# A change to a kernel

A Trainium2 kernel in raw Bass. Each change is traced through the code before it is run; then its result is given, and at the end why.

## The inputs

From the reference program:

~~~python
D_MODEL = 1024
BATCH = 1
SEQ = 256
DEPTH = 4
N_MIXERS = 3
N_A_LAYERS = (DEPTH + 2) // 3
N_B_LAYERS = (DEPTH + 1) // 3
N_C_LAYERS = DEPTH // 3
RMS_EPS = 1e-6
A_EXPAND = 128
A_HEADS = D_MODEL // A_EXPAND
A_HEAD_V = D_MODEL // A_HEADS
A_CHUNK = 64
B_HEAD_DIM = 128
B_HEADS = D_MODEL // B_HEAD_DIM
B_BLOCK = 256
B_TOPK = 3
B_QUERY_BLOCK = 128
REL_BUCKETS = 32
REL_MAX_DISTANCE = 1024
C_WINDOWS = (2, 4, 8, 16)
C_GROUPS = len(C_WINDOWS)
C_GROUP_DIM = D_MODEL // C_GROUPS
D_FF = 4 * D_MODEL
kernel_name = "hybrid_hgrn2_moba_pool_decoder"
_drawn_inputs = setup_inputs
def setup_inputs(seed: int = 0) -> dict:
    key = jax.random.key(seed)
    ks = jax.random.split(key, 16)
    def nrm(k, shape, fan_in):
        return jax.random.normal(k, shape, jnp.float32) * (fan_in ** -0.5)
    def gain(k, shape, s=0.05):
        return 1.0 + s * jax.random.normal(k, shape, jnp.float32)
    return {
        'x': jax.random.normal(ks[0], (BATCH, SEQ, D_MODEL), jnp.float32),
        'norm_mix': gain(ks[1], (DEPTH, D_MODEL)),
        'norm_mlp': gain(ks[2], (DEPTH, D_MODEL)),
        'norm_final': gain(ks[3], (D_MODEL,)),
        'a_w_in': nrm(ks[4], (N_A_LAYERS, D_MODEL, 4 * D_MODEL), D_MODEL),
        'a_lower_bound': jax.random.normal(ks[5], (N_A_LAYERS, A_HEADS * A_EXPAND), jnp.float32),
        'a_head_norm': gain(ks[6], (N_A_LAYERS, A_HEAD_V)),
        'a_w_out': nrm(ks[7], (N_A_LAYERS, D_MODEL, D_MODEL), D_MODEL),
        'b_w_qkv': nrm(ks[8], (N_B_LAYERS, D_MODEL, 3 * D_MODEL), D_MODEL),
        'b_w_out': nrm(ks[9], (N_B_LAYERS, D_MODEL, D_MODEL), D_MODEL),
        'rel_bias': 0.3 * jax.random.normal(ks[10], (REL_BUCKETS, B_HEADS), jnp.float32),
        'c_w_group': nrm(ks[11], (N_C_LAYERS, C_GROUPS, C_GROUP_DIM, C_GROUP_DIM), C_GROUP_DIM),
        'c_scale': gain(ks[12], (N_C_LAYERS, D_MODEL), 0.1),
        'mlp_w1': nrm(ks[13], (DEPTH, D_MODEL, D_FF), D_MODEL),
        'mlp_w2': nrm(ks[14], (DEPTH, D_FF, D_MODEL), D_FF),
    }
def setup_inputs(seed=0):
    import zlib
    import numpy as np
    out = dict(_drawn_inputs(seed))
    spreads = {}
    factors = {'a_lower_bound': 3.053}
    for name, (base, spread) in spreads.items():
        noise = np.random.default_rng([zlib.crc32(name.encode()), seed]).standard_normal(out[name].shape)
        drawn = base * np.exp(spread * noise) if base else spread * noise
        out[name] = __import__('jax').numpy.asarray(drawn.astype(out[name].dtype))
    for name, factor in factors.items():
        out[name] = (out[name] * factor).astype(out[name].dtype)
    return out
~~~

## The kernel

This version passes the check below. Parts that the changes do not touch are left out, as marked.

~~~python
from contextlib import ExitStack
import numpy as np
import concourse.bass as bass
from concourse import mybir
P = 128
ALU = mybir.AluOpType
ACT = mybir.ActivationFunctionType
AX = mybir.AxisListType
F32 = mybir.dt.float32
F32R = mybir.dt.float32r
U8 = mybir.dt.uint8
SEQ, D, DFF, DEPTH, HEADS, BUCKETS = 256, 1024, 4096, 4, 8, 32
KT = D // P
TT = SEQ // P
CH = 512
# ... lines 16 to 18 left out
LEVELS = [1, 2, 4, 8, 16, 32, 64]
# ... lines 20 to 25 left out
def level_masks():
    s, t = np.arange(P)[:, None], np.arange(P)[None, :]
    out = np.zeros((P, 10, P), np.float32)
    for n, m in enumerate(LEVELS):
# ... lines 30 to 52 left out
class Chain:
    def __init__(self, eng, sem):
        self.eng, self.own, self.counts, self.last = eng, sem, {}, None
    def did(self, ins, sem=None, value=None):
        key = "own" if sem is None else sem.name
        self.counts[key] = self.counts.get(key, 0) + 1 if value is None else value
        ins.then_inc(self.own if sem is None else sem, 1)
        self.last = (self.own if sem is None else sem, self.counts[key])
    def settle(self, back=0):
        if self.last:
            self.eng.wait_ge(self.last[0], self.last[1] - back)
def build_decoder(nc, x, norm_mix, norm_mlp, norm_final, a_w_in, a_lower_bound, a_head_norm, a_w_out,
# ... lines 65 to 73 left out
    for layer in range(DEPTH):
# ... lines 75 to 88 left out
    for layer in range(DEPTH):
# ... lines 90 to 96 left out
    with ctx:
        def sb(name, shape, dt=F32):
            return ctx.enter_context(nc.sbuf_tensor(name, shape, dt))
        def sem(name):
            return ctx.enter_context(nc.semaphore(name))
# ... lines 102 to 108 left out
        arena = sb("arena", [P, 12800])
# ... lines 110 to 149 left out
        gz = [carve(at, 512) for at in (0, 512, 2048, 2560)]
        def halves(flat, at, m, swap, count=4 * P):
            if swap:
                at, step = at + 512, m - 512
            else:
                step = m + 512
            return bass.AP(tensor=flat.tensor, offset=flat.offset + at,
                           ap=[list(flat.ap[0]), [2 * m, count // (2 * m)], [step, 2], [1, m]])
        def totals(quad, m):
            if m == 1:
                return hn_flat, 1024 * quad
            return tree_flat, 1008 * quad + 1024 - 2048 // m
        def other_totals(quad, m, swap):
            flat, at = totals(quad, m)
            tile = 512 // m
            at, step = (at + tile + 1, -(tile + 1)) if swap else (at + 1, tile - 1)
            return bass.AP(tensor=flat.tensor, offset=flat.offset + at,
                           ap=[list(flat.ap[0]), [2, 256 // m], [step, 2], [0, m]])
        def whole_tile(flat, at):
            return bass.AP(tensor=flat.tensor, offset=flat.offset + at, ap=[list(flat.ap[0]), [P, 4], [1, 64]])
        def tile_totals(quad, tile):
            flat, at = totals(quad, 64)
            return bass.AP(tensor=flat.tensor, offset=flat.offset + at + 8 * tile + 1,
                           ap=[list(flat.ap[0]), [2, 4], [0, 64]])
        flat_k, flat_q, flat_qf = carve(0, 2048), carve(2048, 2048), carve(8192, 2048)
        bias_back = hn[:, 0:4, :].rearrange("p a (b x) -> p (a b) x", b=2)
        bias_two = carve(6144, HEADS, SEQ)
        probs = carve(8192, 2, 3 * P)
        pT = carve(9216, HEADS, 3 * P)
        bias_row = arena[0:HEADS, 11776:12800]
        gain_rows = arena[0:90, 12288:12288 + P]
        bucket = arena[0:BUCKETS + 1, 4096:4608]
        yh, yl = (w.rearrange("p (t a) b -> p t (a b)", t=TT) for w in (oh, ol))
        x_tok = carve(0, TT, D)
        y_tok = carve(0, 4, CH)
        x_plain = carve(4096, KT, SEQ)
        final_gain = carve(6144, D)
        gained = carve(7168, TT, CH)
        final_sq = carve(8192, TT, CH)
        final_sums, final_base, final_rstd = (arena[:, at:at + w] for at, w in ((9216, 4), (9220, 2), (9222, 2)))
        o_r_at = [hn_flat[:, 512 * p:512 * p + 512] for p in range(4)]
        hb_pair = ctx.enter_context(nc.psum_tensor("hb", [P, 2, 512], F32))
        hb = [hb_pair[:, i, :] for i in range(2)]
        acc = [ctx.enter_context(nc.psum_tensor(f"acc{i}", [P, 512], F32)) for i in range(4)]
        misc_pair = ctx.enter_context(nc.psum_tensor("misc", [P, 2, 512], F32))
        misc = [misc_pair[:, i, :] for i in range(2)]
        bias_dram = nc.dram_tensor("bias_rows", [HEADS, 4 * SEQ], F32, kind="Internal").ap()
        raw_in = [[sem(f"raw_in{p}{u}") for u in range(2)] for p in range(2)]
        hi_done, lo_done, down_done = sem("hi_done"), sem("lo_done"), sem("down_done")
        bank_ready, bank_free = sem("bank_ready"), sem("bank_free")
        acc_ready, y_sb, back_mm = sem("acc_ready"), sem("y_sb"), sem("back_mm")
        x_ready, sq_ready, sum_ready, ms_mm = sem("x_ready"), sem("sq_ready"), sem("sum_ready"), sem("ms_mm")
        first_sum, unit_free = sem("first_sum"), sem("unit_free")
        half_hi = sem("half_hi")
        pair_sum = sem("pair_sum")
        block_in = [sem(f"block_in{kt}") for kt in range(3)]
        block_hi, block_lo = sem("block_hi"), sem("block_lo")
        rstd_ready, hn_done = sem("rstd_ready"), sem("hn_done")
        xh_done, xl_done, col_mm, col_ready = sem("xh_done"), sem("xl_done"), sem("col_mm"), sem("col_ready")
        low_sb, summed, scaled_done, hh_done, hl_done = (sem("low_sb"), sem("summed"), sem("scaled_done"), sem("hh_done"),
                                                         sem("hl_done"))
        act_chain, dve_chain, pool_chain = sem("act_chain"), sem("dve_chain"), sem("pool_chain")
        const_in, tab_in, masks_loaded, mix_gain_in = (sem("const_in"), sem("tab_in"), sem("masks_loaded"),
                                                       sem("mix_gain_in"))
        x_in = [sem("x_in0"), sem("x_in1")]
        pool_const, gains_T, gains_sb = sem("pool_const"), sem("gains_T"), sem("gains_sb")
# ... lines 216 to 222 stand in the diff
        o_mm, osq_done, oms_mm, ors_done, on_done, oh_done, ol_done = (
            sem("o_mm"), sem("osq_done"), sem("oms_mm"), sem("ors_done"), sem("on_done"), sem("oh_done"),
            sem("ol_done"))
        bias_row_mm, bias_row_sb, bias_out, bias_in, s_read = (
            sem("bias_row_mm"), sem("bias_row_sb"), sem("bias_out"), sem("bias_in"), sem("s_read"))
        s_mm, smax, sexp, sscaled, p_mm, p_sb = (sem("s_mm"), sem("smax"), sem("sexp"), sem("sscaled"),
                                                 sem("p_mm"), sem("p_sb"))
        silu_done = sem("silu_done")
        band_loaded, yh_done, yl_done, pool_mm = sem("band_loaded"), sem("yh_done"), sem("yl_done"), sem("pool_mm")
        x_sums, final_gain_in, sums_done, base_done, final_rstd_done, gained_done, out_half_sb, out_rest_sb, out_dma = (
            sem("x_sums"), sem("final_gain_in"), sem("sums_done"), sem("base_done"), sem("final_rstd_done"),
            sem("gained_done"), sem("out_half_sb"), sem("out_rest_sb"), sem("out_dma"))
        block = ctx.enter_context(nc.Block())
        def w_k(t, g, kt, lo, hi):
            return t[:, g % 2, kt // 4, kt % 4 * CH + lo:kt % 4 * CH + hi]
        def w_b(t, g, kt, f):
            return t[:, g % 2, kt // 2, kt % 2 * D + f * P:kt % 2 * D + (f + 1) * P]
        def mix_norm(layer):
            return 2 * layer
        def direct_sums(n):
            return n in (0, 4, 6)
        def columns(n):
            return n // 2 + 1 - (n > 4)
        def pair_count(n):
            return (0, 4, 6).index(n) + 1
        def gain_col(n, f):
            return (0 if n % 2 == 0 else 32) + 8 * (n // 2) + f
        def free_count(layer):
            return {0: 0, 1: 14, 3: 26}[layer]
        def used(g):
            for layer in range(DEPTH):
                for name in ("in", "out", "mlp"):
                    at = first_group.get(f"{name}{layer}")
                    if at is None or g < at:
                        continue
                    k, b = g - at, first_bank[f"{name}{layer}"]
                    if name == "in" and layer % 3 == 2:
                        found = pool_mm, 4, 0
                    elif name != "mlp":
                        found = bank_ready, b + 2 * k + 2, 0
                    elif k == 2 * NCH - 1:
                        found = acc_ready, 4 * (layer + 1), 0
                    elif k > 1 and k % 2 == 0:
                        found = down_done, (NCH - 1) * layer + k // 2, 2
                    else:
                        found = bank_ready, b + 2 * (k if k < 2 else (k + 1) // 2) + 2, 4
            return found
        def o_count(layer):
            return {0: 0, 1: 4, 3: 8}[layer]
        o_banks = [misc[0], misc[1], acc[2], acc[3]]
        ms_banks = [acc[0], acc[1], acc[0], acc[1]]
        out_banks = [misc[0], misc[1], hb[0], hb[1]]
        pool_banks = [hb[0], hb[1], acc[0], acc[1]]
        def x_of(n):
            return x_plain if n == 2 * DEPTH - 1 else xT
        up_pairs = [misc_pair, hb_pair]
        def ms_bank(n):
            return acc[3] if n % 2 else misc[0]
        def level_after(quarter):
            return quarter - 3 if 3 <= quarter <= 18 else None
        def wait_level_taken(eng, j, level):
            quad, at = divmod(level, 8)
            if at == 7:
                eng.wait_ge(cross_sb, 2 * j + quad + 1)
            else:
                eng.wait_ge(g_read, 14 * j + 7 * quad + at + 1)
        @block.sync
        def _(sp):
# ... lines 291 to 314 left out
            for layer in range(DEPTH):
                for g in range(first_group[f"in{layer}"], first_group[f"mlp{layer}"]):
# ... lines 317 to 327 left out
                    if layer == 1 and g == first_group["in1"] + 3:
                        sp.wait_ge(bias_out, 16)
                        sp.wait_ge(ms_mm, mix_norm(layer) + 1)
                        for to, first in ((bias_two, 2 * SEQ), (bias_back, SEQ - P + 1)):
                            sp.dma_start(to, bass.AP(tensor=bias_dram.tensor, offset=first,
                                                     ap=[[1, P], [4 * SEQ, HEADS], [1, to.shape[2]]])).then_inc(bias_in, 16)
# ... lines 334 to 359 left out
            for t in range(TT):
                for c, there in ((0, out_half_sb), (1, out_rest_sb)):
                    cs = slice(c * CH, (c + 1) * CH)
                    sp.wait_ge(there, t + 1)
# ... lines 364 to 366 left out
        def _(pe):
# ... lines 368 to 615 left out
            for layer in range(DEPTH):
# ... lines 617 to 620 left out
                if layer % 3 == 0:
# ... lines 622 to 637 left out
                    def level_product(level):
# ... lines 639 to 644 left out
                        quad, lev = divmod(level, 8)
                        if lev == 7:
                            pe.wait_ge(k_done, 14 * j + 7 * quad + 7)
                        else:
                            pe.wait_ge(k_sb, 14 * j + 7 * quad + lev + 1)
                        for h in range(4):
                            at = 1024 * quad + h * P
                            if lev == 7:
                                pk, pq = kq[:, quad, 0, h, :], qf[:, quad, 1, h, :]
                            else:
                                pk = pick[lev % 2][:, h * P:(h + 1) * P]
                                pq = halves(flat_qf, at, LEVELS[lev], True, P)
                            mm = pe.matmul(gb[:, h * P:(h + 1) * P], pk, pq, start=True, stop=True)
                        mm.then_inc(g_mm, 1)
                    def diagonal_products(quad):
                        pe.wait_ge(fk_done, 4 * j + 2 * (quad + 1))
# ... lines 661 to 829 left out
        def _(act):
            ch = Chain(act, act_chain)
            act.add_instruction(mybir.InstLoadActFuncSet(name=nc.get_next_instruction_name(), engine=act.engine,
                                                         act_func_set_id=LN_EXP_SET, ins=[], outs=[]))
# ... lines 834 to 880 left out
            def turn(ins):
                ins.then_inc(gate_act, 1)
# ... lines 883 to 886 left out
            for layer in range(DEPTH):
# ... lines 888 to 911 left out
                if layer % 3 == 0:
# ... lines 913 to 917 left out
                    def sigmoids(b):
                        act.wait_ge(f_z, 4 * j + b + 1)
                        z = scratch[b % 2][0].rearrange("p (t x) -> p t x", t=TT)
                        own = [(bank_of(ff, b), -1.0), (bank_of(kq, b), 1.0)]
                        for to, sign in own:
                            ch.did(act.activation(to.rearrange("p t h x -> p t (h x)"), z, ACT.Exp, scale=sign))
                        for to, _ in own:
                            flat = to.rearrange("p t h x -> p t (h x)")
                            ch.settle(1)
                            ch.did(act.activation(flat, flat, ACT.Ln, bias=1.0))
                        for last, (to, _) in enumerate(own):
                            ch.settle(1 - last)
                            if layer == 0:
                                flat = to.rearrange("p t h x -> p t (h x)")
                                ins = act.activation(flat, flat, ACT.Exp, scale=-1.0)
                            else:
                                for h in range(2):
                                    ins = act.activation(to[:, :, h, :], to[:, :, h, :], ACT.Exp, scale=-1.0,
                                                         bias=bounds[:, 1, 2 * b + h:2 * b + h + 1])
                        ins.then_inc(fk_done, 1)
                    def silu(i):
# ... lines 939 to 941 left out
                        to = scratch[i % 2][1]
                        if i < 4:
                            z = bank_of(qq, i).rearrange("p t h x -> p t (h x)")
                            ch.did(act.activation(to.rearrange("p (t x) -> p t x", t=TT), z, ACT.Exp, scale=-1.0))
                        else:
                            ch.did(act.activation(to, gz[i - 4], ACT.Exp, scale=-1.0))
                        ch.settle()
                        ch.did(act.activation(to, to, ACT.Ln, bias=1.0))
                        ch.settle()
                        act.activation(to, to, ACT.Exp, scale=-1.0).then_inc(sig_done, 1)
# ... lines 952 to 962 left out
                    def cross_copy(quad):
                        act.wait_ge(g_mm, 16 * j + 8 * quad + 8)
                        act.wait_ge(att_zero, j + 1)
# ... lines 966 to 984 left out
                    def k_pick(level):
                        quad, lev = divmod(level, 8)
                        if lev == 0:
                            act.wait_ge(fk_done, 4 * j + 2 * quad + 2)
                            if quad:
                                act.wait_ge(g_mm, 16 * j + 7)
                        else:
                            act.wait_ge(k_done, 14 * j + 7 * quad + lev)
                            if lev >= 2:
# ... lines 994 to 996 left out
                        m = LEVELS[lev]
                        act.activation(pick[lev % 2].rearrange("p (a s x) -> p a s x", s=2, x=m),
# ... lines 999 to 1050 left out
                elif layer % 3 == 1:
                    def softmax(h):
                        act.wait_ge(smax, h + 1)
                        for t, cs in ((0, slice(0, P)), (1, slice(P, 3 * P))):
                            k = 2 * (h % 2) + t
                            ins = act.activation(probs[:, h % 2, cs], probs[:, h % 2, cs], ACT.Exp,
                                                 bias=small[:, 4 + k:5 + k], accum_out=small[:, 8 + k:9 + k])
                            ins.then_inc(sexp, 1)
# ... lines 1059 to 1159 left out
        def _(dve):
# ... lines 1161 to 1169 left out
            def take_x(n, update, between={}, early=()):
                def lo(f):
                    dve.wait_ge(xh_done, 8 * n + f + 1)
                    ch.did(dve.scalar_tensor_tensor(out=xl[:, f, :], in0=x_of(n)[:, f, :],
                                                    scalar=gains[:, gain_col(n, f):gain_col(n, f) + 1],
                                                    in1=xh[:, f, :].bitcast(F32), op0=ALU.mult, op1=ALU.subtract),
# ... lines 1176 to 1223 left out
            def start_or_blocks(k):
                if k == 2:
                    for kt in range(4):
                        first_block(kt)
                start(k)
            take_x(0, start_or_blocks)
            split_unit(0, 1)
            add_pairs(0)
            split(1)
            dve.wait_ge(masks_loaded, 16)
            ch.did(dve.tensor_copy(masks[:, :, :], masks_in))
            turns = {"act": 0, "dve": 0}
            def turn(ins):
                ch.did(ins, gate_dve)
                turns["dve"] += 1
            def after_act():
                turns["act"] += 1
                dve.wait_ge(gate_act, turns["act"])
            for layer in range(DEPTH):
                n = mix_norm(layer)
                g0, b0 = first_group[f"in{layer}"], first_bank[f"in{layer}"]
                j = layer // 3
                if layer == 1:
                    dve.wait_ge(bias_row_mm, 1)
                    ch.did(dve.tensor_copy(bias_row[:, 2 * SEQ:4 * SEQ], acc[2][0:HEADS, :]))
                    ch.did(dve.tensor_copy(bias_row[:, 0:2 * SEQ], acc[2][0:HEADS, ::-1]), bias_row_sb)
                if layer % 2:
                    split(g0 + 1)
                if layer == 2:
                    gm = g0 + 1
                    for half, done, count in ((0, half_hi, 1), (1, hi_done, 2 * gm + 1)):
                        part = slice(1024 * half, 1024 * half + 1024)
                        dve.wait_ge(done, count)
                        ins = dve.tensor_tensor(wlo[:, gm % 2, 0, part], raw[:, gm % 2, 0, part],
                                                whi[:, gm % 2, 0, part].bitcast(F32), ALU.subtract)
                    ins.then_inc(lo_done, 1)
                if layer % 3 == 0:
                    def over_banks(flat):
                        return flat.rearrange("p (h t x) -> p h t x", h=2, t=TT)
                    def bank_of(region, b):
                        h = 2 * (b % 2)
                        return region[:, b // 2, :, h:h + 2, :].rearrange("p t h x -> p h t x")
                    def scaled(out, bank):
                        return dve.tensor_tensor(out, over_banks(bank),
                                                 rstd[:, :].rearrange("p (h t x) -> p h t x", h=1, t=TT)
                                                 .to_broadcast([P, 2, TT, P]), ALU.mult)
                    def tokens_of(region, b):
                        h = 2 * (b % 2)
                        return region[:, b // 2, :, h:h + 2, :].rearrange("p t h x -> p t (h x)")
                    def f_evict(b):
                        k = (0, 1, 4, 5)[b]
                        dve.wait_ge(bank_ready, b0 + k + 1)
                        if b >= 2:
                            dve.wait_ge(fk_done, 4 * j + b - 1)
                        out = scratch[b % 2][0].rearrange("p (t h x) -> p h t x", h=2, t=TT)
                        if b < 2:
                            ch.did(scaled(out, acc[b][:, :]))
                        else:
                            ch.did(scaled(out, hb[b % 2][:, :]), bank_free, free_count(layer) + k - 1)
                    def f_bound(b):
                        ch.settle()
                        ch.did(dve.tensor_scalar(scratch[b % 2][0], scratch[b % 2][0], -SATURATED, SATURATED,
                                                 ALU.max, ALU.min), f_z)
                    def f_c(b):
                        if layer == 3:
                            dve.wait_ge(fk_done, 4 * j + b + 1)
# ... lines 1290 to 1296 stand in the diff
                        ch.did(scaled(bank_of(qq, b), hb[k % 2][:, :]), bank_free, free_count(layer) + k - 1)
                        ch.settle()
                        z = tokens_of(qq, b)
                        ch.did(dve.tensor_scalar(z, z, -SATURATED, None, ALU.max), silu_z)
                    def q_silu(b):
                        dve.wait_ge(sig_done, 8 * j + b + 1)
                        ch.settle()
                        ch.did(dve.tensor_tensor(tokens_of(qq, b), tokens_of(qq, b),
                                                 scratch[b % 2][1].rearrange("p (t x) -> p t x", t=TT), ALU.mult), silu_done)
                    def gate_evict(p):
                        if p == 0:
                            dve.wait_ge(g_mm, 16 * j + 8)
                            dve.wait_ge(diag_mm, 4 * j + 2)
                            dve.wait_ge(bank_free, free_count(layer) + 10)
                        dve.wait_ge(bank_ready, b0 + 13 + p)
                        ch.did(dve.tensor_tensor(gz[p].rearrange("p (a b) -> p a b", a=2),
                                                 hb[p % 2][:, :].rearrange("p (a b) -> p a b", a=2),
                                                 rstd[:, :].rearrange("p (a b) -> p a b", a=1)
                                                 .to_broadcast([P, 2, SEQ]), ALU.mult),
                               bank_free, free_count(layer) + 11 + p)
                        ch.settle()
                        ch.did(dve.tensor_scalar(gz[p], gz[p], -SATURATED, None, ALU.max), silu_z)
                    def gate_silu(p):
                        dve.wait_ge(sig_done, 8 * j + 5 + p)
                        ch.settle()
                        ch.did(dve.tensor_tensor(gz[p], gz[p], scratch[p % 2][1], ALU.mult), silu_done)
                    def factors(quad):
                        dve.wait_ge(fk_done, 4 * j + 2 * quad + 2)
# ... lines 1325 to 1336 stand in the diff
                            ch.did(dve.tensor_tensor(q, q, tile_totals(quad, 1), ALU.mult), p_done[quad])
                        else:
                            q = halves(flat_qf, at, m, True)
                            ch.did(dve.tensor_tensor(q, q, other_totals(quad, m, True), ALU.mult), p_done[quad])
                    def key_operands(level):
                        quad, lev = divmod(level, 8)
                        at, m = 1024 * quad, LEVELS[lev - 1]
# ... lines 1344 to 1350 stand in the diff
                            ch.did(dve.tensor_tensor(k, k, tile_totals(quad, 0), ALU.mult), k_done)
                        else:
                            k = halves(flat_k, at, m, False)
                            ch.did(dve.tensor_tensor(k, k, other_totals(quad, m, False), ALU.mult), k_done)
                    def over_heads(mask):
                        return mask.rearrange("p (h x) -> p h x", h=1).to_broadcast([P, 4, P])
                    def select(level):
                        dve.wait_ge(g_mm, 16 * j + level + 1)
                        gb = acc[2 + level % 2][:, :].rearrange("p (h x) -> p h x", h=4)
                        if level % 8 == 1:
                            dve.wait_ge(g_read, 14 * j + 7 * (level // 8) + 1)
                        ch.settle()
                        ch.did(dve.copy_predicated(cmb, over_heads(masks[:, level % 8, :]), gb), g_read)
                    def diagonals(quad):
                        if quad:
                            dve.wait_ge(o_mm, o_count(layer) + 2)
                        else:
                            dve.wait_ge(att_zero, j + 1)
                        for tile in range(TT):
                            dve.wait_ge(diag_mm, 4 * j + 2 * quad + tile + 1)
                            own = (acc if quad else misc)[tile][:, :].rearrange("p (h x) -> p h x", h=4)
                            ch.did(dve.copy_predicated(att[:, :, 2 * tile, :], over_heads(masks[:, 7, :]), own), diag_read)
                    def part_tiles(quad):
                        ch.settle()
                        ch.did(dve.copy_predicated(att[:, :, 0, :], over_heads(masks[:, 8, :]), cmb))
                        ch.did(dve.copy_predicated(att[:, :, 2, :], over_heads(masks[:, 9, :]), cmb), part_done)
                        ch.settle()
                    out0 = first_group[f"out{layer}"]
                    def o_norm(p):
                        dve.wait_ge(ors_done, 4 * j + p + 1)
                        ch.settle()
                        r = o_r_at[p]
                        ch.did(dve.tensor_tensor(r, o_banks[p][:, :], r, ALU.mult))
                        ch.settle()
                        ch.did(dve.scalar_tensor_tensor(out=gz[p], in0=r, scalar=gains[:, 72 + j:73 + j], in1=gz[p],
                                                        op0=ALU.mult, op1=ALU.mult), on_done)
                    def o_lo(p):
                        dve.wait_ge(oh_done, o_count(layer) + p + 1)
                        ch.did(dve.tensor_tensor(ol[:, 2 * p:2 * p + 2, :], gz[p].rearrange("p (a b) -> p a b", a=2),
                                                 oh[:, 2 * p:2 * p + 2, :].bitcast(F32), ALU.subtract), ol_done)
                    dve.wait_ge(rstd_ready, n + 1)
                    f_evict(0)
                    f_bound(0)
                    f_evict(1)
                    f_bound(1)
                    split_unit(g0 + 2, 0)
                    column(n)
                    if layer == 0:
                        dve.wait_ge(gains_T, 2)
                        ch.did(dve.tensor_copy(gains[:, 32:90], acc[2][:, 32:90]), gains_sb)
                    q_evict(0)
                    split_unit(g0 + 2, 1)
                    f_c(0)
                    f_c(1)
                    for quarter in range(24):
                        level = level_after(quarter - 1)
                        if quarter in (6, 8):
                            q_evict(quarter // 2 - 1)
                        if quarter in (3, 11):
                            key_operands(1 + quarter // 11 * 8)
                        if level is not None and level % 8 != 7:
                            operands(level + 1)
                            if level % 8 < 6:
                                key_operands(level + 2)
                            if level % 8:
                                select(level)
                        if quarter == 11:
                            part_tiles(0)
                            diagonals(0)
                        if quarter == 0:
                            q_evict(1)
                        if quarter in (2, 4):
                            f_evict(1 + quarter // 2)
                            f_bound(1 + quarter // 2)
                        if quarter == 18:
                            gate_evict(0)
                        if quarter == 20:
                            gate_evict(1)
# ... lines 1429 to 1435 stand in the diff
                            factors(0)
                        if quarter in (4, 6):
                            f_c(quarter // 2)
                        if quarter in (7, 9):
                            q_silu(2 + quarter // 9)
                        if quarter == 16:
                            diagonals(1)
                        if quarter == 19:
                            part_tiles(1)
                        if quarter in (19, 21, 23):
                            gate_silu(quarter // 2 - 9)
                        if quarter in (20, 21):
                            o_norm(quarter - 20)
                        if quarter in (22, 23):
                            o_lo(quarter - 22)
                        if quarter % 2:
                            split_unit(g0 + 3 + quarter // 4, quarter // 2 % 2)
                    gate_evict(3)
                    split_unit(out0 + 1, 0)
                    gate_silu(3)
                    o_norm(2)
                    o_norm(3)
                    o_lo(2)
                    o_lo(3)
                    split_unit(out0 + 1, 1)
                elif layer % 3 == 1:
                    def row_max(h):
                        dve.wait_ge(s_mm, h + 1)
                        k = 2 * (h % 2)
                        if h >= 2:
                            dve.wait_ge(p_mm, h - 1)
                        ch.settle()
                        if h == 0:
                            dve.wait_ge(bias_in, 16 * 2)
                        ch.did(dve.tensor_tensor(probs[:, h % 2, 0:P], acc[h % 2][:, 0:P], bias_back[:, h, ::-1], ALU.add))
                        ch.did(dve.tensor_tensor(probs[:, h % 2, P:2 * P], acc[h % 2][:, P:2 * P], bias_two[:, h, 0:P],
                                                 ALU.add))
                        ch.did(dve.tensor_tensor(probs[:, h % 2, 2 * P:3 * P], acc[h % 2][:, 2 * P:3 * P],
                                                 bias_two[:, h, SEQ - 1:P - 1:-1], ALU.add), s_read)
                        if h >= 2:
                            dve.wait_ge(sexp, 2 * (h - 1))
                        ch.settle()
                        ch.did(dve.tensor_reduce(small[:, k:k + 1], probs[:, h % 2, 0:P], AX.X, ALU.max))
                        ch.did(dve.tensor_reduce(small[:, k + 1:k + 2], probs[:, h % 2, P:3 * P], AX.X, ALU.max))
                        ch.settle()
                        ch.did(dve.tensor_scalar(small[:, 4 + k:6 + k], small[:, k:k + 2], -1.0, None, ALU.mult), smax)
                    def normalise(h):
                        k = 2 * (h % 2)
                        dve.wait_ge(sexp, 2 * (h + 1))
                        ch.settle()
                        ch.did(dve.reciprocal(small[:, 12 + k:14 + k], small[:, 8 + k:10 + k]))
                        ch.settle()
                        for t, cs in ((0, slice(0, P)), (1, slice(P, 3 * P))):
                            ch.did(dve.tensor_scalar(probs[:, h % 2, cs], probs[:, h % 2, cs],
                                                     small[:, 12 + k + t:13 + k + t], None, ALU.mult), sscaled)
                    column(n)
                    def empty(k):
                        dve.wait_ge(bank_ready, b0 + k + 1)
                        c, i = divmod(k, 2)
                        h = 4 * (c // 2) + 2 * i
                        r = rstd[:, :].rearrange("p (a b) -> p a b", a=1).to_broadcast([P, 2, SEQ])
                        z = (hb if c else acc)[i][:, :].rearrange("p (a b) -> p a b", a=2)
                        if c >= 4:
                            ins = dve.tensor_scalar(v[:, i, (c - 4) * CH:(c - 3) * CH], hb[i][:, :],
                                                    rcol[:, i:i + 1], None, ALU.mult)
                        elif c % 2 == 0:
                            ins = dve.scalar_tensor_tensor(out=qT[:, h:h + 2, :], in0=z, scalar=float(P) ** -0.5,
                                                           in1=r, op0=ALU.mult, op1=ALU.mult)
                        else:
                            ins = dve.tensor_tensor(kT[:, h:h + 2, :], z, r, ALU.mult)
                        ch.did(ins, bank_free, free_count(layer) + k + 1)
# ... lines 1507 to 1523 left out
                else:
                    for c in range(2):
                        for t in range(TT):
                            cs = slice(c * CH, (c + 1) * CH)
                            dve.wait_ge(yh_done, 2 * c + t + 1)
                            ch.did(dve.scalar_tensor_tensor(out=yl[:, t, cs], in0=acc[2 * c + t][:, :],
                                                            scalar=rcol[:, t:t + 1], in1=yh[:, t, cs].bitcast(F32),
                                                            op0=ALU.mult, op1=ALU.subtract), yl_done)
                bo = first_bank.get(f"out{layer}")
                def mixed(k):
# ... lines 1534 to 1538 left out
                    if layer % 3 == 2:
                        for i in range(2):
                            f = 2 * k + i
                            ins = dve.scalar_tensor_tensor(out=xT[:, f, :], in0=pool_banks[k][:, i * SEQ:(i + 1) * SEQ],
                                                           scalar=gains[:, 64 + f:65 + f], in1=xT[:, f, :],
                                                           op0=ALU.mult, op1=ALU.add)
                            ch.did(ins, x_ready if i else None)
# ... lines 1546 to 1565 left out
                def hidden(par, r_at, first=False):
# ... lines 1567 to 1571 left out
                    for i in range(2):
# ... lines 1573 to 1579 left out
                        dve.scalar_tensor_tensor(out=z, in0=z, scalar=0.0,
                                                 in1=rstd[:, :].rearrange("p (a b) -> p a b", a=1)
                                                 .to_broadcast([P, 2, SEQ]),
                                                 op0=ALU.max, op1=ALU.mult).then_inc(scaled_done, 1)
# ... lines 1584 to 1602 left out
                with dve.Fori(0, (NCH - 2) // 2) as it:
                    for c in range(2):
                        split(g + 4 + 2 * c, it)
                        hidden(c, 4 * it + (r0 + 4 + 2 * c))
                        split(g + 5 + 2 * c, it)
                if layer == 2:
                    after_act()
                    turn(dve.tensor_tensor(bounds[:, 0, :], bounds[:, 3, :], bounds[:, 4, :], ALU.add))
                if g + 2 * NCH < n_groups:
                    split(g + 2 * NCH)
                if layer == 2:
                    after_act()
                    ch.settle()
                    ch.did(dve.tensor_tensor(bounds[:, 1, :], bounds[:, 1, :], bounds[:, 0, :], ALU.subtract))
                    turn(dve.tensor_tensor(bounds[:, 2, :], bounds[:, 2, :], bounds[:, 0, :], ALU.subtract))
                def mlp_out(k):
                    dve.wait_ge(back_mm, 4 * layer + k + 1)
                    ch.did(dve.tensor_tensor(xT[:, 2 * k:2 * k + 2, :], out_banks[k][:, :].rearrange("p (a b) -> p a b", a=2),
                                             xT[:, 2 * k:2 * k + 2, :], ALU.add), x_ready)
                    ch.settle()
                if layer < DEPTH - 1:
                    take_x(n + 2, mlp_out)
                    if direct_sums(n + 2):
                        add_pairs(n + 2)
            dve.wait_ge(final_gain_in, 16)
            for t in range(TT):
                own = slice(t, t + 1)
                dve.wait_ge(sums_done, t + 1)
                ch.did(dve.tensor_scalar(final_base[:, own], final_sums[:, own], 1.0 / D, EPS, ALU.mult, ALU.add), base_done)
                ch.did(dve.tensor_tensor(gained[:, t, :], acc[t][:, :], final_gain[:, 0:CH], ALU.mult), gained_done)
            for t in range(TT):
                dve.wait_ge(final_rstd_done, t + 1)
                ch.did(dve.scalar_tensor_tensor(out=x_tok[:, t, CH:D], in0=acc[2 + t][:, :], scalar=final_rstd[:, t:t + 1],
                                                in1=final_gain[:, CH:D], op0=ALU.mult, op1=ALU.mult), out_rest_sb)
        @block.gpsimd
        def _(pool):
            ch = Chain(pool, pool_chain)
            ch.did(pool.memset(ident[:, :], 0.0))
            ch.settle()
            ch.did(pool.affine_select(out=ident[:, :], in_=ident[:, :], compare_op=ALU.not_equal, fill=1.0, base=0,
                                      pattern=[[-1, P]], channel_multiplier=1), pool_const)
            ch.settle()
            ch.did(pool.memset(ones[:, :], 1.0), pool_const)
            ch.settle()
            ch.did(pool.memset(eps_col[:, :], EPS), pool_const)
            ch.settle()
            ch.did(pool.memset(tab[BUCKETS:BUCKETS + 1, :], MASKED), pool_const)
            def sum_squares(n):
                pool.wait_ge(sq_ready, 2 * n + 1)
                if n:
                    pool.wait_ge(ms_mm, n)
                ch.settle()
                ch.did(pool.tensor_tensor(hn[:, 0:2, :], hn[:, 0:2, :], hn[:, 2:4, :], ALU.add))
                if n % 2 or direct_sums(n):
                    ch.settle()
                    ch.did(pool.tensor_tensor(hn[:, 0, :], hn[:, 0, :], hn[:, 1, :], ALU.add),
                           first_sum if n % 2 else sum_ready)
                    return
                pool.wait_ge(sq_ready, 2 * n + 2)
                ch.settle()
                ch.did(pool.tensor_tensor(hn[:, 4:6, :], hn[:, 4:6, :], hn[:, 6:8, :], ALU.add))
                ch.settle()
                ch.did(pool.tensor_tensor(hn[:, 0:2, :], hn[:, 0:2, :], hn[:, 4:6, :], ALU.add), sum_ready)
            sum_squares(0)
            for layer in range(DEPTH):
                n = mix_norm(layer)
# ... lines 1669 to 1687 stand in the diff
                sum_squares(n + 1)
                if layer < DEPTH - 1:
                    sum_squares(n + 2)
_INS = ['x', 'norm_mix', 'norm_mlp', 'norm_final', 'a_w_in', 'a_lower_bound', 'a_head_norm', 'a_w_out', 'b_w_qkv',
        'b_w_out', 'rel_bias', 'c_w_group', 'c_scale', 'mlp_w1', 'mlp_w2']
_OUTS = [((1, SEQ, D), 'float32')]
def kernel(**inputs):
    import concourse.bacc as _bacc
    from concourse.bass_utils import run_bass_kernel_spmd as _run
    nc = _bacc.Bacc("TRN2", target_bir_lowering=False, num_devices=1)
    arrays, args = {}, []
    given = {name: np.ascontiguousarray(inputs[name]) for name in _INS}
    given |= {'decay': decay_sums(), 'mask': level_masks(), 'bucket': bucket_rows(), 'inv': inverse_counts(),
              'band': pool_band()}
    for name, a in given.items():
        arrays[f"in_{name}_dram"] = a
        args.append(nc.dram_tensor(f"in_{name}_dram", a.shape, mybir.dt.from_np(a.dtype), kind="ExternalInput").ap())
    for i, (shape, dtype) in enumerate(_OUTS):
        dt = mybir.dt.from_np(np.dtype(dtype))
        args.append(nc.dram_tensor(f"out_{i}_dram", shape, dt, kind="ExternalOutput").ap())
    build_decoder(nc, *args)
    r = _run(nc, [arrays], core_ids=[0])
    return r.results[0]["out_0_dram"]
~~~

## The check

Each version is built for the chip and then run in the instruction-level simulator with its race detector on. The run must end, and the outputs must be finite and agree with the reference within bounds. A version can fail by a data race, a semaphore race, a deadlock, NaN or inf, wrong values, a read of memory that it has not written, or a refusal by the build. The simulator fills memory that was never written with NaN and refuses most reads of bytes that still belong to an earlier tile.

## Change 1, to the kernel above

~~~diff
--- before.py
+++ after.py
@@ -216,7 +216,7 @@
         xT_mm = sem("xT_mm")
         gate_act, gate_dve = sem("gate_act"), sem("gate_dve")
         silu_z, sig_done = sem("silu_z"), sem("sig_done")
-        f_z, fk_done, f_ready, tree_ready = sem("f_z"), sem("fk_done"), sem("f_ready"), sem("tree_ready")
+        f_z, fk_done = sem("f_z"), sem("fk_done")
         p_done, k_done, k_sb, g_mm, g_read, cross_sb = ([sem("p_done0"), sem("p_done1")], sem("k_done"), sem("k_sb"), sem("g_mm"), sem("g_read"),
                                                         sem("cross_sb"))
         diag_mm, diag_read, part_done, att_zero = sem("diag_mm"), sem("diag_read"), sem("part_done"), sem("att_zero")
@@ -1290,7 +1290,7 @@
                             for h in range(2):
                                 f = bank_of(ff, b)[:, h, :, :]
                                 ins = dve.tensor_scalar(f, f, bounds[:, 3, 2 * b + h:2 * b + h + 1], None, ALU.add)
-                            ch.did(ins, f_ready)
+                            ch.did(ins)
                     def q_evict(b):
                         k = (2, 3, 6, 7)[b]
                         dve.wait_ge(bank_ready, b0 + k + 1)
@@ -1325,12 +1325,21 @@
                         ch.settle()
                         own = slice(1024 * quad, 1024 * quad + 1024)
                         ch.did(dve.tensor_tensor(flat_qf[:, own], flat_q[:, own], hn_flat[:, own], ALU.mult), p_done[quad])
+                    def block_totals(quad):
+                        if layer == 0:
+                            dve.wait_ge(fk_done, 4 * j + 2 * quad + 2)
+                        for m in LEVELS[:6]:
+                            flat, at = totals(quad, m)
+                            count = 1024 // m
+                            pairs = flat[:, at:at + count].rearrange("p (n two) -> p n two", two=2)
+                            to, there = totals(quad, 2 * m)
+                            ch.settle()
+                            ch.did(dve.tensor_tensor(to[:, there:there + count // 2], pairs[:, :, 0], pairs[:, :, 1],
+                                                     ALU.mult))
                     def operands(level):
                         quad, lev = divmod(level, 8)
                         at, m = 1024 * quad, LEVELS[lev - 1]
                         dve.wait_ge(g_mm, 16 * j + level)
-                        if lev == 1:
-                            dve.wait_ge(tree_ready, 2 * j + quad + 1)
                         ch.settle()
                         if lev == 7:
                             q = whole_tile(flat_qf, at + 512)
@@ -1344,7 +1353,6 @@
                         dve.wait_ge(k_sb, 14 * j + 7 * quad + lev)
                         if lev == 1:
                             dve.wait_ge(diag_mm, 4 * j + 2 * quad + 2)
-                            dve.wait_ge(tree_ready, 2 * j + quad + 1)
                         ch.settle()
                         if lev == 7:
                             k = whole_tile(flat_k, at)
@@ -1429,7 +1437,10 @@
                         if quarter == 22:
                             gate_evict(2)
                         if quarter == 10:
+                            block_totals(1)
                             factors(1)
+                        if quarter == 0:
+                            block_totals(0)
                         if quarter == 1:
                             q_silu(0)
                             q_silu(1)
@@ -1669,19 +1680,6 @@
                 j = layer // 3
                 if layer % 3 == 0:
                     pool.memset(att[:, :, :, :], 0.0).then_inc(att_zero, 1)
-                    for quad in range(2):
-                        if layer == 0:
-                            pool.wait_ge(fk_done, 4 * j + 2 * quad + 2)
-                        else:
-                            pool.wait_ge(f_ready, 2 * quad + 2)
-                        for m in LEVELS[:6]:
-                            flat, at = totals(quad, m)
-                            count = 1024 // m
-                            pairs = flat[:, at:at + count].rearrange("p (n two) -> p n two", two=2)
-                            to, there = totals(quad, 2 * m)
-                            ch.settle()
-                            ch.did(pool.tensor_tensor(to[:, there:there + count // 2], pairs[:, :, 0], pairs[:, :, 1],
-                                                      ALU.mult), tree_ready if m == 32 else None)
                 if layer == 1:
                     pool.wait_ge(bias_row_sb, 1)
                     pool.dma_start(bias_dram, bias_row).then_inc(bias_out, 16)
~~~

### Trace

1. The diff, in order.
 - Semaphore line: `f_ready` and `tree_ready` are no longer allocated; `f_z` and `fk_done` stay.
 - `f_c`: the layer 3 add on `ff` now counts on `dve_chain` instead of `f_ready`.
 - New DVE function `block_totals(quad)`: reads `hn_flat` and `tree_flat`, writes `tree_flat`, waits on `fk_done` in layer 0.
 - `operands` and `key_operands`: the `tree_ready` waits at `lev == 1` are gone.
 - Quarter loop: `block_totals(1)` at quarter 10 before `factors(1)`, and `block_totals(0)` at quarter 0.
 - Pool: the loop over quads that built the same products is removed, with its waits on `fk_done` and `f_ready`.

2. Ranges of the new writes. `totals(quad, 1)` is `hn_flat` at 1024*quad. For m=1, quad 0, count is 1024: 512 pairs go to `totals(0, 2)`, tree 0..511. m=2: reads 0..511, writes 512..767. m=8: reads 768..895, writes at 1024-128=896, 64 words, so 896..959. m=32 (last): reads at 1024-64=960, 32 words, and writes 16 words at 1024-32=992, so 992..1007. Quad 1 adds 1008 and ends at 2015. Input and output never overlap in one instruction and quads do not meet. The expressions are the removed Pool ones word for word, so the bytes and the arithmetic are unchanged.

3. Dependence inside the tree. Each level after the first reads what the previous DVE instruction wrote. The Trainium skill's vector engine page warns that the DRAIN does not make a same-engine read-after-write safe. Here `ch.settle()` stands before each product and waits for `self.last`, which from the second product of a quad on is the previous product's `dve_chain` value. With six levels there are six settles. The chain is closed link by link.

4. Who writes the leaves in layer 0? ACT `sigmoids(b)` ends with `ins.then_inc(fk_done, 1)` after writing `ff` and `kq` of bank b. Do two increments cover quad 0? `bank_of(region, b)` picks `b // 2` as the quad, so b=0,1 fill quad 0 and b=2,3 fill quad 1. The waits are `fk_done >= 2` and `>= 4`, right for j=0. `factors(quad)` reads the same `hn_flat` slice behind the same threshold, which ties `ff` to `hn_flat`. Both leaf sets are complete.

5. Leaves in layer 3, where `block_totals` has no external wait. `f_c(0)` and `f_c(1)` precede the loop and wait `fk_done >= 5` and `>= 6`, then add the bounds in place. `block_totals(0)` at quarter 0 follows `q_evict(1)`, whose last operation counts on `silu_z`; the first settle waits on that. Does that also cover the add, recorded earlier on `dve_chain`? The skill states VectorE is strict FIFO, and a held completion of a later vector instruction lies behind the earlier ones; additionally, `q_evict(1)` contains an inner `ch.settle()`. For quad 1, `f_c(2)` runs at quarter 4 and `f_c(3)` at quarter 6, with waits 7 and 8, while the tree is at quarter 10. Even the h=0 add of each pair, which has no increment, is followed by the h=1 add that has one. The leaves are final.

6. The order in the quarter body against the readers. `level_after(quarter - 1)` is quarter-4. Quarter 0: no level, `q_evict(1)`, then `block_totals(0)`. Quarter 1: `factors(0)`. Quarter 3: `key_operands(1)`, the first partner read, of m=1 totals. Quarter 4: level 0, `operands(1)` and `key_operands(2)`, the first read of tree words 0..511. Quarter 10: level 6, `operands(7)` on quad 0, then `block_totals(1)` and `factors(1)`. Quarter 11: `key_operands(9)`. Quarter 12: level 8, `operands(9)` and `key_operands(10)`. The last tree read, level 15, comes at quarter 18. Every tree is built before use, and each reader has `ch.settle()` before the product, so the removed `tree_ready` waits are replaced by the chain.

7. Could DVE now block ACT or PE? At quarter 0 in layer 0 it waits for `fk_done >= 2`. ACT needs `f_z` 1 and 2, given by `f_bound(0)` and `f_bound(1)` before the loop. If ACT puts a silu between them, `silu_z` 1 comes from `q_evict(0)` and 2 from `q_evict(1)`, both before `block_totals(0)`. Old code took `q_silu(0)` and the `fk_done >= 2` of `factors(0)` at quarter 1, and no `split_unit` of the loop lies between, since quarter 0 is even. At quarter 10, `factors(1)` waits for the same `fk_done >= 4` anyway. No cycle arises.

8. Is later or earlier writing of the tree hazardous to a neighbour buffer? Where `tree_flat` lies is left out. The Pool products had no completion deadline before the `tree_ready` wait in quarter 3 (quad 0) or quarter 11 (quad 1). The new ones run after the same `fk_done` values and before those points, so their place is one the old synchronisation allowed. Layer 3 rewrites layer 0's tree from the same engine that read it, behind settles.

9. What did the removed Pool block hold back? After the `att` memset the Pool now goes on to `sum_squares(n + 1)`, which waits `sq_ready >= 2*n + 3` and `ms_mm >= n + 1` before touching `hn`. For layer 0 these are 3 and 1; for layer 3, 15 and 7. The squares being summed are those of the updated x, so `sq_ready` comes after DVE has delivered `x_ready`, past the whole quarter loop. The Pool's settle falls back on its previous `sum_ready` record, still a real increment. `att_zero` is raised by the memset as before.

10. Counts. `dve_chain` gains six per quad, plus the `f_c` adds, and `Chain` computes each wait from its own counts. One engine increments it in program order. The Pool chain loses its increments and its Python counts together. None falls in a `Fori` body. Left-out lines cannot be checked for uses of the deleted names; every printed use is gone.

11. Legality: `tensor_tensor` with fp32 SBUF views, inputs stepping by two and starting in the same partition, is ordinary VectorE work, and no PSUM is touched.

12. Weighing: the riskiest new access is the layer 3 read of `hn_flat` by `block_totals` without its own `fk_done` wait; `f_c`'s `dve.wait_ge(fk_done, 4 * j + b + 1)` with the following `ch.settle()` closes it. No fault is found in the printed lines, so the forecast is a pass, with doubt only for left-out lines.

Verdict before the run: it passes the check (chance of passing: 91 in 100).

### Result

The version failed with a data race.

~~~text
RaceCondition: Single-core race (core 0)
WRITE(arena) without proper synchronization with prior op WRITE(arena) which is Pool instruction #13, but this WRITE is only synchronized with Pool instructions through #12.
Prior Instruction I-9287 :  PL Memset out=[dt.float32@arena_set+10240:[[12800, 128], [1, 1536]]] mode=Const constant=0  update:S[att_zero]++1
Current Instruction I-7837 : DVE CopyPredicated wait:S[k_done]>=8 out=[dt.float32@arena_set+10240:[[12800, 128], [384, 4], [1, 128]]] in=[dt.uint8@masks_set+1024:[[1280, 128], [0, 4], [1, 128]], dt.float32@arena_set+11776:[[12800, 128], [1, 512]]]  update:S[dve_chain]++1
~~~

## Trying a fix

The message pairs Pool's `att` memset (prior line, 1536 words at 10240, raising `att_zero`) with a DVE `copy_predicated` (current line). Its mask offset 1024 is `masks[:, 8, :]` and its input at 11776 is `cmb`, so it is the first write of `part_tiles`. `k_done>=8` is the settle after `key_operands(9)`, 7 + 1, hence `part_tiles(0)` at quarter 11 in layer 0. The wait on `att_zero` stands only in `diagonals(0)`, which runs next. Before the change, `key_operands` waited for `tree_ready`, raised by Pool after the memset, and so covered it by accident; the deleted `tree_ready` waits set the race off. The repair must order the memset before the first DVE write of `att`. The head of `part_tiles` does this for layers 0 and 3; `cross_copy` and `diagonals(0)` already wait, and `diagonals(1)` follows them.

~~~diff
--- before.py
+++ after.py
@@ -1380,4 +1380,5 @@
                             ch.did(dve.copy_predicated(att[:, :, 2 * tile, :], over_heads(masks[:, 7, :]), own), diag_read)
                     def part_tiles(quad):
+                        dve.wait_ge(att_zero, j + 1)
                         ch.settle()
                         ch.did(dve.copy_predicated(att[:, :, 0, :], over_heads(masks[:, 8, :]), cmb))
~~~

The new wait counts the memset's own increment: 1 in layer 0 and 2 in layer 3, since Pool raises `att_zero` once in each. It adds no increment, count or space. Pool's memset waits for nothing that DVE produces after quarter 11, so no cycle is expected. The remaining doubt is another ordering through `tree_ready` in left-out lines, which the first race may have hidden; the printed uses of `att` show none. Chance of passing: 90 in 100.

The patched version passed the check.

The run confirms that DVE needed the `att_zero` wait before `part_tiles(0)`; the patched version was not run on a chip. The patch cures the fault and keeps the tree on DVE. The waits in `diagonals(0)` and `part_tiles(1)` now repeat it. "The wait on `att_zero` stands only in `diagonals(0)`" holds for DVE alone: ACT's `cross_copy` has one too.

## Why change 1 failed

The deciding rule comes from the message and the Trainium skill's architecture overview: engines are independent, and unsynchronised access to the same memory is a hazard. What protected `att` before was the Pool's program order behind `tree_ready`, not a wait of its own. On a chip a late memset would erase the copied tile. The memset is issued early, so a bad run is improbable, but nothing forbids it; not run.

The trace in hindsight. Step 9 stopped short. It asked what the removed Pool block held back on the Pool, then closed with "`att_zero` is raised by the memset as before". It never listed who writes `att` on DVE or whether each waits for `att_zero`.

Step 6 likewise concluded that "the removed `tree_ready` waits are replaced by the chain". The chain replaces only the order of the tree bytes.

The printed `part_tiles` of the failing version opens with only `ch.settle()`, a wait on DVE's own work. ACT's `cross_copy(0)` does wait for `att_zero`, but the message shows DVE ordered after Pool instructions only through #12, so no other wait of DVE had brought it that order indirectly.

Step 12 looked for the risk in the new accesses and found no fault in the printed lines, although the unguarded write in `part_tiles` is printed. The tree ranges of step 2 and the `fk_done` thresholds of step 4 hold.

To carry over. When a semaphore wait is deleted, as when work moves from one engine to another, list everything that the wait also covered: if the increment is on a compute instruction, the earlier compute instructions of the signalling engine (not its DMAs), here a memset, and what that engine had itself waited for. Check that each conflicting access to those bytes, read or write, is still ordered after them, by a wait of its own or indirectly through another.
